# A change to a kernel

A Trainium2 kernel in raw Bass. Each change is traced through the code before it is run; then its result is given, and at the end why.

## The inputs

From the reference program:

~~~python
D_MODEL = 1024
BATCH = 1
SEQ = 512
DEPTH = 1
DEC_BATCH = 8
DEC_SEQ = 1
PAST_LEN = 2048
PAGE_SIZE = 128
HEAD_DIM = 64
D_MIX = D_MODEL
GROUP_W = D_MIX // 4
C_CONV = GROUP_W
H_NSA = GROUP_W // HEAD_DIM
H_MOBA = GROUP_W // HEAD_DIM
C_POOL = GROUP_W
CONV_W = 31
L_CMP = 32
CMP_STRIDE = 16
L_SEL = 64
N_SEL = 16
WINDOW = 512
MOBA_BLOCK = 256
MOBA_TOPK = 3
POOL_WINDOWS = (2, 4, 8, 16)
POOL_GROUPS = len(POOL_WINDOWS)
POOL_GW = C_POOL // POOL_GROUPS
POOL_MAX = max(POOL_WINDOWS)
D_FF = 4 * D_MODEL
ALPHA = (2 * DEPTH) ** 0.25
BETA = (8 * DEPTH) ** -0.25
LN_EPS = 1e-5
Q_CHUNK = 64
WIN_QBLOCK = 128
ATTN_SCALE = HEAD_DIM ** -0.5
N_CONV_IN = 2 * C_CONV
N_NSA_Q = H_NSA * HEAD_DIM
N_NSA_KV = 6 * HEAD_DIM
N_NSA_G = 3 * H_NSA
N_MOBA_IN = 3 * H_MOBA * HEAD_DIM
N_POOL_IN = C_POOL
N_IN = N_CONV_IN + N_NSA_Q + N_NSA_KV + N_NSA_G + N_MOBA_IN + N_POOL_IN
IN_SPLITS = tuple(int(s) for s in np.cumsum([N_CONV_IN, N_NSA_Q, N_NSA_KV, N_NSA_G, N_MOBA_IN]))
~~~

The reference program's inputs, by name, type and shape:

~~~text
x_prompt: float32 [1, 512, 1024]
x_sample: float32 [8, 1, 1024]
cache_moba_kv: float32 [1, 160, 128, 2, 4, 64]
cache_nsa_kv: float32 [1, 160, 128, 4, 64]
state_nsa_win: float32 [1, 8, 512, 2, 64]
state_conv: float32 [1, 8, 30, 256]
state_pool: float32 [1, 8, 15, 256]
page_table: int32 [8, 16]
w_in: float32 [1, 1024, 2188]
conv_dw: float32 [1, 31, 256]
conv_dw_b: float32 [1, 256]
conv_ln_g: float32 [1, 256]
conv_ln_b: float32 [1, 256]
conv_pw: float32 [1, 256, 256]
nsa_cmp_pos: float32 [1, 2, 32, 64]
nsa_cmp_w1: float32 [1, 2, 2048, 64]
nsa_cmp_w2: float32 [1, 2, 64, 64]
pool_w: float32 [1, 4, 64, 64]
pool_scale: float32 [1, 256]
w_out: float32 [1, 1024, 1024]
ln1_g: float32 [1, 1024]
ln1_b: float32 [1, 1024]
w_up: float32 [1, 1024, 4096]
w_down: float32 [1, 4096, 1024]
ln2_g: float32 [1, 1024]
ln2_b: float32 [1, 1024]
~~~

## The kernel

This version passes the check below. Parts that the changes do not touch are left out, as marked.

~~~python
import concourse.bass as bass
from concourse import mybir
from contextlib import ExitStack
# ... lines 4 to 9 stand in the diff
AX = mybir.AxisListType
P = 128
D = 1024
KT = D // P
T, B = 512, 8
NT = T + B
HALF = NT // 2
H, HD = 4, 64
# ... lines 18 to 21 left out
NCMP_P = T // 16 - 1
# ... lines 23 to 26 left out
NEG = -1e30
FF = 4 * D
NG = 4
QT = T // P
S_CMP, S_Q, S_KSEL, S_KWIN, S_V, S_GATE, S_CA, S_CG, S_PO, S_MQ, S_MK, S_MV = 0, 1, 3, 4, 5, 6, 7, 9, 11, 13, 15, 17
NSLOT = 19
PANEL_SLOT = [S_CMP, S_CA, S_CA + 1, S_CG, S_CG + 1, S_Q, S_Q + 1, S_PO, S_PO + 1, S_MQ, S_MQ + 1,
              S_GATE, S_KSEL, S_V, S_MK, S_MK + 1, S_MV, S_MV + 1]
NSA_PANEL = PANEL_SLOT.index(S_Q + 1)
N_IN_PANELS = len(PANEL_SLOT)
GATE_PANEL = PANEL_SLOT.index(S_GATE)
NGATE = 12
# ... lines 39 to 43 left out
for _kind, _g in (("up", 0), ("up", 1), ("down", 0), ("up", 2), ("down", 1), ("up", 3), ("down", 2), ("down", 3)):
    FFN += [(_kind, _g, _n) for _n in range(KT)]
FF0 = OUT0 + KT
# ... lines 47 to 71 stand in the diff
    tl += [("split", 0)]
    tl += [("xsplit", k) for k in range(KT)]
    def panel(i, mid=()):
        out = []
        if i + 1 < N_PANELS and i + 1 != OUT0:
            out.append(("split", i + 1))
        if i + NRAW < N_PANELS and (i >= OUT0 or i + NRAW < OUT0):
            out.append(("load_panel", i + NRAW))
        out.append(("mm", i))
# ... lines 81 to 100 stand in the diff
    pending = []
    att = 0
    M = lambda lo, hi: [s for u in range(lo, hi) for s in (("mu", u), ("mp", u - 1))]
    extras = {15: M(1, 2) + [("ctr", 0), ("zrow", 0)] + M(2, 3) + [("cimp", 0)],
              16: M(3, 4) + [("zrow", 1)] + M(4, 7),
              17: M(7, 11)}
# ... lines 107 to 114 stand in the diff
        if i == 1:
            tl.append(("load_nsa", 0))
        if i == 2:
            tl.append(("load_state", 0))
# ... lines 119 to 144 left out
    side = [("zrow", 2), ("own", 0), ("vrow", 0), ("vrow", 1), ("msplit", 0), ("msplit", 1), ("msplit", 2), ("msplit", 3)]
    for u in range(11, MU + 1):
        side += [("mu", u), ("selv", u - 11), ("mp", u - 1)]
    side += [("selv", k) for k in range(MU + 1 - 11, 4 * (B - 1))]
    side += [("stat", k) for k in range(3)] + [PAD] * PADS[0] + [("comb", 0)] + [PAD] * PADS[1] + [("comb", 1)] + [PAD] * PADS[2] + [("back", 0)] + [PAD] * PADS[3]
# ... lines 150 to 156 stand in the diff
        tl += panel(i, [("mean", 0, i - OUT0 - 1)] if i > OUT0 else [])
    tl += [("mean", 0, KT - 1), ("ln", 0)]
# ... lines 159 to 163 left out
TL = timeline()
ACC = []
for _s in TL:
    if _s[0] == "mm" and (len(_s) == 2 or _s[2] == 0):
        ACC.append(("mm", _s[1]))
    if _s[0] in ("pool", "cmean", "cvar"):
# ... lines 170 to 177 left out
    kind, n = key
# ... lines 179 to 182 left out
    return {"pool": 0, "cmean": 1, "cvar": 0, "cpw": 0}[kind]
def nread(key):
# ... lines 185 to 191 stand in the diff
        _banks = (_n % 2,)
    if _k == "mu":
# ... lines 194 to 199 stand in the diff
        _banks = (0, 1, 2)
    if _k == "mpv":
        _banks = (1, 2)
    for _b in _banks:
# ... lines 204 to 206 left out
def build(nc, a, o):
    ctx = ExitStack()
    with ctx:
        def sem(name):
            return ctx.enter_context(nc.semaphore(name))
        at = [16512]
        def place(name, shape, dt=F32, offset=None):
            size = 4
            for s in shape[1:]:
                size *= s
            if offset is None:
                offset = at[0]
                at[0] += (size + 31) // 32 * 32
            return nc.alloc_sbuf_tensor_at(name, shape, dt, offset=offset)
        o_xres = at[0]
        xres = place("xres", [P, KT, NT])
        o_op = at[0]
# ... lines 224 to 230 left out
        zT = place("zT", [P, NSLOT, NT])
        o_a = at[0]
        w1 = place("w1", [P, 16, P])
        at[0] = o_a + 16384
        nsa_ring = place("nsa_ring", [P, 2, PAGES, 192])
        o_m = at[0]
# ... lines 237 to 244 stand in the diff
        WB = place("WB", [B, 13, P], F32, o_op + 2 * NT * 4)
        hidH = [place(f"hidH{g}", [P, KT, NT], F32R, o_z + g * 2 * KT * NT * 4) for g in range(2)]
# ... lines 247 to 260 left out
        OM = place("OM", [P, MU, HD], F32, o_a)
        kcT = place("kcT", [HD, B, P])
        Pwin = place("Pwin", [P, B, P], F32, at[0] - 4096)
# ... lines 264 to 270 stand in the diff
        vc = place("vc", [P, B, HD])
        kcp = place("kcp", [P, 32])
        vcp = place("vcp", [P, HD])
        xc = place("xc", [P, 2, 8, 34], F32, o_a + 16384 + 12288)
# ... lines 275 to 277 left out
        bias = place("bias", [P, 1])
        bias_parts = place("bias_parts", [P, 2])
        gT = place("gT", [P, QT, NGATE])
# ... lines 281 to 286 left out
        ps_small = place("ps_small", [P, 32])
# ... lines 288 to 307 left out
        nmW, lW = st[:, 128:136], st[:, 136:144]
        nmM, gM, lM = st[:, 144:176], st[:, 176:208], st[:, 208:240]
# ... lines 310 to 315 stand in the diff
                 [lM.rearrange("p (b s) -> p s b", s=4)[:, k, :] for k in range(4)])
        assert at[0] <= 229344, at[0]
        psum = ctx.enter_context(nc.psum_tensor("psum", [P, 8, 512], F32))
        def acc(key):
            p = PAIR[ACC_NO[key]]
            return psum[:, 2 * p:2 * p + 2, :]
        def read(eng, key):
            eng.wait_ge(acc_read[reader(key)], nread(key))
        def bank_read(eng, k, step):
            eng.wait_ge(bfree[k], nth(k, step) + 1)
        raw_in = [sem(f"raw_in{i}") for i in range(NRAW)]
        xk_in = [sem(f"x_in{k}") for k in range(KT)]
        x_in, small_in, w1_in, ids_in = sem("x_in"), sem("small_in"), sem("w1_in"), sem("ids_in")
        nsa_in = [sem(f"nsa_in{i}") for i in range(2)]
        moba_in = [sem(f"moba_in{i}") for i in range(4)]
        win_in, selv_in, state_in = sem("win_in"), sem("selv_in"), sem("state_in")
        out_state, out_z, out_y, out_early, out_conv, out_rows = (
            sem("out_state"), sem("out_z"), sem("out_y"), sem("out_early"), sem("out_conv"), sem("out_rows"))
        xh_done, xl_done = sem("xh_done"), sem("xl_done")
        h_done, l_done, mm_done = sem("h_done"), sem("l_done"), sem("mm_done")
        acc_read = [sem("acc_read_by_scalar"), sem("acc_read_by_vector")]
        const_done = sem("const_done")
        vch, ach, pch, vtap, vln = sem("vector_chain"), sem("scalar_chain"), sem("gpsimd_chain"), sem("tap_done"), sem("ln_scaled")
        bias_in = sem("bias_in")
        xc_done, cmp_mm, cmp_t1, cmp_u, cmp_th, hid_done, kv_mm, kc_done = (
            sem("xc_done"), sem("cmp_mm"), sem("cmp_t1"), sem("cmp_u"), sem("cmp_th"), sem("hid_done"), sem("kv_mm"), sem("kc_done"))
        qn_done, qm_done = sem("qn_done"), sem("qm_done")
# ... lines 343 to 351 stand in the diff
            sem("cact"), sem("cpw_mm"), sem("cpw_done"))
        bfree = [sem(f"bank_free{k}") for k in range(4)]
        csc_mm, csc_sub, csc_exp, csc_done, ctr_mm, ctr_done, cimp_mm, sel_done = (
            sem("csc_mm"), sem("csc_sub"), sem("csc_exp"), sem("csc_done"), sem("ctr_mm"), sem("ctr_done"),
            sem("cimp_mm"), sem("sel_done"))
        win_mm, win_sub, win_exp, win_l = sem("win_mm"), sem("win_sub"), sem("win_exp"), sem("win_l")
        ms_mm, mmax, mexp, mt_mm, mpt, mp_mm, om_done = (
            sem("ms_mm"), sem("mmax"), sem("mexp"), sem("mt_mm"), sem("mpt"), sem("mp_mm"), sem("om_done"))
        stat_mm, stat_done, comb_sub, comb_exp, wb_done, back_mm, back_done = (
            sem("stat_mm"), sem("stat_done"), sem("comb_sub"), sem("comb_exp"), sem("wb_done"), sem("back_mm"),
            sem("back_done"))
        pscaled, st_mm, spt, spt2, spv_mm, md_done, mpv_mm, fin_o, fin_mm, fin_done = (
            sem("pscaled"), sem("st_mm"), sem("spt"), sem("spt2"), sem("spv_mm"), sem("md_done"), sem("mpv_mm"),
            sem("fin_o"), sem("fin_mm"), sem("fin_done"))
        mixh, mixl = sem("mixh"), sem("mixl")
# ... lines 367 to 480 left out
        def _(pe):
# ... lines 482 to 490 left out
            def panel(i, q=0, parts=1):
                key = ("mm", i)
# ... lines 493 to 496 left out
                M = P
                if i < N_IN_PANELS:
                    xh, xl = opH, opL
                    if i == GATE_PANEL:
                        M = NGATE
# ... lines 502 to 542 left out
            def sel_scores(b):
                if b >= 2:
                    pe.wait_ge(ssel_sub, b - 1)
                for j in range(4):
                    half, pg = j // 2, j % 2
# ... lines 548 to 597 stand in the diff
                if n:
                    pe.wait_ge(bfree[k], n)
                else:
                    read(pe, ACC[max(m for m in range(NACC1) if PAIR[m] == k // 2)])
            for step in TL:
# ... lines 603 to 636 left out
                elif kind == "vrow":
                    bank(n % 2, step)
                    read(pe, ("mm", PANEL_SLOT.index(S_MV + n)))
# ... lines 640 to 652 stand in the diff
                    for hf in range(2):
                        last = mm(acc(step)[:, hf, 0:HALF], vec[:, V_PO + n * P:V_PO + (n + 1) * P], pb[:, hf * HALF:(hf + 1) * HALF],
# ... lines 655 to 709 left out
                elif kind == "mu":
                    u = n
                    if u < MU:
# ... lines 713 to 716 left out
                        for hp in range(2):
                            for j in range(4):
                                last = mm(psum[32 * j:32 * j + 32, 0, 0:P], QM[:, hp, u // 4, :],
                                          moba_ring[u % 4][:, j, hp * P:(hp + 1) * P], start=(hp == 0), stop=(hp == 1),
                                          skip_group_check=True)
# ... lines 722 to 791 left out
                elif kind == "fin":
# ... lines 793 to 796 left out
                    for k, src in ((0, On), (1, Om)):
                        for c in range(2):
                            last = nc.tensor.transpose(psum[0:HD, k, c * P:(c + 1) * P], src[:, c, :], ident)
                    last.then_inc(fin_mm, 1)
                elif kind == "mean":
                    k = part[0]
# ... lines 803 to 811 stand in the diff
                    if k == KT - 1:
                        last.then_inc(ln_mm, 1)
                elif kind == "ln":
# ... lines 815 to 821 left out
        def _(act):
            fn = nc.scalar.activation
            steps = [0]
            def chain(ins):
                steps[0] += 1
                ins.then_inc(ach, 1)
                act.wait_ge(ach, steps[0])
# ... lines 829 to 831 left out
            for step in TL:
# ... lines 833 to 844 left out
                elif kind == "evac" and n < N_IN_PANELS:
                    act.wait_ge(mm_done, n + 1)
                    slot, src = PANEL_SLOT[n], acc(("mm", n))[:, :, 0:HALF]
# ... lines 848 to 894 left out
                elif kind == "zrow":
                    act.wait_ge(zr_mm, n + 1)
                    if n == 0:
                        fn(zs[:, 0, 0:NGATE], psum[0:B, 0, 0:NGATE], ACT.Copy)
                        fn(zs[:, 1:4, :], psum[0:B, 0, P:512].rearrange("p (a b) -> p a b", a=3), ACT.Copy).then_inc(bfree[0], 1)
                    else:
                        fn(zs[:, 4 * n:4 * n + 4, :], psum[0:B, n % 2, :].rearrange("p (a b) -> p a b", a=4), ACT.Copy).then_inc(bfree[n % 2], 1)
                elif kind == "vrow":
                    act.wait_ge(zc_mm, n + 3)
                    fn(Vn[:, n + 1, :, :], psum[:, n % 2, :].rearrange("p (a b) -> p a b", a=QT), ACT.Copy).then_inc(bfree[n % 2], 1)
                elif kind == "selv" and n % 2 == 1:
                    if n == 1:
                        act.wait_ge(ids_in, 16)
                        act.wait_ge(mm_done, N_IN_PANELS)
                    for p in range(n * 4, n * 4 + 4):
# ... lines 910 to 943 stand in the diff
                    fn(zview(zT[:, S_PO + n, :]), acc(step)[:, :, 0:HALF], ACT.Copy, scale=vec[:, V_PS + n:V_PS + n + 1]).then_inc(acc_read[0], 1)
                elif kind == "cmean":
# ... lines 946 to 949 left out
                elif kind == "cvar":
                    act.wait_ge(cv_mm, 1)
                    act.wait_ge(const_done, NCONSTS)
                    fn(zview(zT[:, S_CG, :]), acc(step)[:, :, 0:HALF], ACT.Sqrt, bias=epsc).then_inc(acc_read[0], 1)
                    act.wait_ge(cn_done, 1)
                    fn(zT[:, S_CG:S_CG + 2, :], yc[:, :, :], ACT.Tanh, scale=0.5).then_inc(cth, 1)
                elif kind == "cpw":
                    for m in range(2):
                        act.wait_ge(cpw_mm, m + 1)
# ... lines 959 to 969 left out
                elif kind == "mu":
                    u = n
                    if u < MU:
# ... lines 973 to 977 left out
                        fn(Pm[:, u % 2, :], psum[:, 0, 0:P], ACT.Exp, bias=nmM[:, u:u + 1],
                           accum_out=lM[:, u:u + 1]).then_inc(bfree[0], 1)
# ... lines 980 to 983 left out
                elif kind == "back":
                    act.wait_ge(back_mm, 1)
                    fn(Wt[:, :, :], psum[:, 0, 0:13 * B].rearrange("p (s b) -> p s b", b=B), ACT.Copy).then_inc(bfree[0], 1)
                    fn(g0, psum[:, 1, 0:2], ACT.Copy).then_inc(bfree[1], 1)
                elif kind == "spv" and n < B:
# ... lines 989 to 991 left out
                    fn(PTw[:, n % 2, :, :], psum[:, 2, 0:P].rearrange("p (j h) -> p j h", j=4)[:, :, 0:H], ACT.Copy).then_inc(bfree[2], 1)
                elif kind == "fin":
                    act.wait_ge(fin_mm, 1)
                    for h in range(H):
                        base = HD * (h % 2)
                        last = fn(zT[base:base + HD, S_Q + h // 2, T:NT],
                                  psum[0:HD, 0, 0:256].rearrange("p (b x) -> p b x", x=32)[:, :, h], ACT.Copy)
                    last.then_inc(bfree[0], 1)
                elif kind == "msplit":
                    if n == 0:
# ... lines 1002 to 1008 stand in the diff
                    fn(opH[:, k, :], zT[:, MIX_SLOT[k], :], ACT.Copy).then_inc(mixh, 1)
                elif kind == "evac" and n >= FF0 and FFN[n - FF0][0] == "up":
                    g, m = FFN[n - FF0][1:]
                    act.wait_ge(mm_done, n + 1)
# ... lines 1013 to 1017 left out
                    if m == 0 and g >= 2:
                        act.wait_ge(mm_done, FF0 + FFN.index(("down", g - 2, KT - 1)) + 1)
# ... lines 1020 to 1037 left out
        def _(pool):
            steps = [0]
            def chain(ins):
                steps[0] += 1
                ins.then_inc(pch, 1)
                pool.wait_ge(pch, steps[0])
# ... lines 1044 to 1047 left out
            for kind, n, *part in TL:
                if kind == "pdiff":
                    read(pool, ("mm", PANEL_SLOT.index(S_PO + 1)))
                    tt, copy = nc.gpsimd.tensor_tensor, nc.gpsimd.tensor_copy
# ... lines 1052 to 1072 left out
                    for lo, w in ((0, w0), (HD, w1_)):
                        rows = slice(lo, lo + HD)
                        chain(copy(pb[rows, T:NT], sp[rows, n, :, 15]))
                        for k in range(1, w):
# ... lines 1077 to 1089 stand in the diff
                elif kind == "evac" and n >= FF0 and FFN[n - FF0][0] == "up":
                    read(pool, ("mm", n))
                    if up_no >= 2:
                        pool.wait_ge(hid_l_done, up_no - 1)
                    nc.gpsimd.tensor_tensor(hsq[:, up_no % 2, :], relu[:, up_no % 2, :], relu[:, up_no % 2, :], ALU.mult).then_inc(sq_done, 1)
                    up_no += 1
        @block.vector
        def _(dve):
            tt, ts, stt, red = nc.vector.tensor_tensor, nc.vector.tensor_scalar, nc.vector.scalar_tensor_tensor, nc.vector.tensor_reduce
            steps = [0]
            def chain(ins):
                steps[0] += 1
                ins.then_inc(vch, 1)
                dve.wait_ge(vch, steps[0])
            def zview(ap):
                return ap.rearrange("p (a b) -> p a b", a=2)
            def spread(ap, m):
                return ap.unsqueeze(len(ap.shape)).to_broadcast(list(ap.shape) + [m])
# ... lines 1108 to 1112 left out
            for step in TL:
# ... lines 1114 to 1155 left out
                elif kind in ("qn", "qm"):
                    read(dve, ("mm", PANEL_SLOT.index(S_Q + 1) if kind == "qn" else PANEL_SLOT.index(S_MQ + 1)))
                    dve.wait_ge(const_done, NCONSTS)
                    for h in range(H):
                        base = HD * (h % 2)
# ... lines 1161 to 1174 left out
                elif kind == "taps":
                    for k, t in TAPS[n[0]:n[1]]:
                        w = vec[:, V_DW + t * CW + k:V_DW + t * CW + k + 1]
                        if k == 0:
                            ts(yc[:, t, 0:T], zc[:, t, 0:T], w, vec[:, V_DWB + t:V_DWB + t + 1], ALU.mult, ALU.add).then_inc(vtap, 1)
                        else:
                            dve.wait_ge(vtap, taps - 1)
                            stt(yc[:, t, 0:T], zc[:, t, k:k + T], w, yc[:, t, 0:T], ALU.mult, ALU.add).then_inc(vtap, 1)
                        taps += 1
                    if n[1] == len(TAPS):
                        tmp = Vn[:, 0, :, :].rearrange("p a b -> p (a b)")[:, 0:B * CW].rearrange("p (b k) -> p b k", b=B)
                        for t in range(2):
                            chain(tt(tmp, sc[:, t], spread_at(vec[:, V_DW + t * CW:V_DW + (t + 1) * CW], 1, B), ALU.mult))
                            chain(red(yc[:, t, T:NT], tmp, AX.X, ALU.add))
                            last = ts(yc[:, t, T:NT], yc[:, t, T:NT], vec[:, V_DWB + t:V_DWB + t + 1], None, ALU.add)
                        last.then_inc(conv_done, 1)
# ... lines 1191 to 1232 stand in the diff
                        last = tt(zview(yc[:, t, :]), zview(yc[:, t, :]), acc(step)[:, :, 0:HALF], ALU.subtract)
                    last.then_inc(acc_read[1], 1)
                elif kind == "cvar":
# ... lines 1236 to 1242 left out
                    stt(yc[:, :, :], zT[:, S_CG:S_CG + 2, :], 1.0, yc[:, :, :], ALU.add, ALU.mult).then_inc(cact, 1)
# ... lines 1244 to 1298 left out
                elif kind == "stat":
# ... lines 1300 to 1304 left out
                    if n == 0:
                        for k in range(4):
                            for half in range(2):
                                s = psum[0:B, k, :].rearrange("p (s j x) -> p s j x", s=4, j=4)[:, :, 2 * half:2 * half + 2, 0:H]
                                lo = half * 16 + (k % 2) * 8
# ... lines 1310 to 1428 left out
                elif kind == "fin":
                    dve.wait_ge(fin_mm, 1)
                    for h in range(H):
                        base = HD * (h % 2)
# ... lines 1433 to 1479 left out
def layouts(x):
# ... lines 1481 to 1492 left out
        for s, base in ((S_MQ, 0), (S_MK, 256), (S_MV, 512)):
# ... lines 1494 to 1499 left out
    for kind, g, n in FFN:
# ... lines 1501 to 1504 left out
    nsa = x["cache_nsa_kv"][0]
# ... lines 1506 to 1510 left out
    win = x["state_nsa_win"][0]
# ... lines 1512 to 1516 left out
    def put(at, v, rows=slice(0, P)):
        v = np.asarray(v).reshape(v.shape[0], -1)
        vec[rows, at:at + v.shape[1]] = v
    tiles = lambda v: v.reshape(-1, P).T
# ... lines 1521 to 1532 left out
    for g in range(4):
        lo = HD * (g % 2)
        put(V_PO + g // 2 * P + lo, x["pool_w"][0, g], slice(lo, lo + HD))
    def rows(v):
        v = np.pad(v, ((0, 0), (0, 1), (0, 0)))
        return f(v.transpose(2, 0, 1).reshape(2, P, B, v.shape[1]).transpose(1, 0, 2, 3))
# ... lines 1539 to 1548 stand in the diff
    for h in range(H):
        cst[:, C_HM + h] = p_ % 32 == h
# ... lines 1551 to 1595 left out
~~~

## The check

Each version is built for the chip and then run in the instruction-level simulator with its race detector on. The run must end, and the outputs must be finite and agree with the reference within bounds. A version can fail by a data race, a semaphore race, a deadlock, NaN or inf, wrong values, a read of memory that it has not written, or a refusal by the build. The simulator fills memory that was never written with NaN and refuses most reads of bytes that still belong to an earlier tile. The race detector takes semaphore waits and drains, with what follows from them, as order. Queue order serves between TensorE's matmuls and transposes, except in the row-tile case below; on another engine it does not order a compute instruction's write after an earlier compute instruction's read, whatever the distance. It also counts as data races, when nothing orders them, two engines on one PSUM bank and 32-partition quadrant, reads included; two matmuls from different row tiles of one tiling mode into one bank and quadrant; and two Pool instructions in which different Q7 cores both read or both write the same 16 partitions, the cores being counted from each operand's start partition. A wait on an engine's compute instruction covers its earlier compute instructions. Most reads of SBUF or PSUM bytes last written under another tensor's name are refused, padding included.

## Change 1, to the kernel above

~~~diff
--- before.py
+++ after.py
@@ -4,6 +4,7 @@
 import numpy as np
 F32 = mybir.dt.float32
 F32R = mybir.dt.float32r
+BF16 = mybir.dt.bfloat16
 I32 = mybir.dt.int32
 ALU = mybir.AluOpType
 ACT = mybir.ActivationFunctionType
@@ -47,25 +48,31 @@
 N_PANELS = FF0 + len(FFN)
 NRAW, NW = 3, 2
 NCONSTS = 7
-C_ID, C_CAUS, C_CMPM, C_COVER, C_DELTA, C_HM, C_INVC, C_INVW = 0, 128, 256, 380, 413, 421, 425, 457
-NCONST = 459
+C_ID, C_MASK, C_COVER, C_DELTA, C_HM, C_INVC, C_INVW, C_PICK = 0, 128, 318, 351, 359, 363, 395, 397
+NCONST = 413
+M_ID, M_CAUS, M_CMP = 0, 128, 256
 V_DW, V_DWB, V_CG, V_CB, V_PS, V_G1, V_B1, V_G2, V_B2, V_POS, V_W2, V_PW, V_PO = (
     0, 62, 64, 66, 68, 70, 78, 86, 94, 102, 134, 198, 710)
 NVEC = 966
-UNITS = [(_k, _h, _i) for _i in range(QT) for _h in range(H) for _k in ("cmp", "sel", "win")]
-UNITS += [("moba", _h, _i) for _i in range(QT) for _h in range(H)]
-NU = len(UNITS)
-NNSA = 3 * H * QT
-GROUP = [u // 3 if u < NNSA else NNSA // 3 + u - NNSA for u in range(NU)]
-NGROUP = GROUP[-1] + 1
-FIRST = [u == 0 or GROUP[u] != GROUP[u - 1] for u in range(NU)]
-LAST = [u == NU - 1 or GROUP[u] != GROUP[u + 1] for u in range(NU)]
+ROWS = [r for _i in range(QT) for r in [("cmp", 0, _i)] + [(_k, _t, _i) for _k in ("sel", "win") for _t in range(2)]]
+NR0 = len(ROWS)
+ROWS += [("moba", _t, _i) for _i in range(QT) for _t in range(2)]
+NR = len(ROWS)
+COLS = [c for _t in range(2) for c in [("cmp", _t, 0)] + [(_k, _t, _j) for _k in ("sel", "win") for _j in range(QT)]]
+COLS += [("moba", _t, _j) for _t in range(2) for _j in range(QT)]
+NC = len(COLS)
+OUTS_OF = [("nsa", 0), ("nsa", 1), ("moba", 0), ("moba", 1)]
+BRANCH = {"cmp": 0, "sel": 1, "win": 2, "moba": 3}
+def out_of(n):
+    kind, t, j = COLS[n]
+    return OUTS_OF.index(("moba" if kind == "moba" else "nsa", t))
+COL_FIRST = [n == 0 or out_of(n) != out_of(n - 1) for n in range(NC)]
+COL_LAST = [n == NC - 1 or out_of(n) != out_of(n + 1) for n in range(NC)]
 MU = B * 4
-LAG = 3
 ATT_PANEL = 15
 PAD = ("pad", 0)
-PADS = (0, 0, 0, 0, 0)
-PER_PANEL = 7
+PADS = (3, 6, 6, 0, 0)
+ROW_PIECES = (7, 7, 6)
 TAPS = [(k, t) for k in range(CW) for t in range(2)]
 def timeline():
     tl = [("load_x", 0), ("load_panel", 1), ("load_small", 0), ("load_panel", 2), ("load_w1", 0)]
@@ -81,20 +88,16 @@
         out += list(mid)
         out.append(("evac", i))
         return out
-    def spread(first, n, extras):
+    def spread(groups, extras):
         out = []
-        for q in range(n):
-            out.append(("att", first + q))
+        n = len(groups)
+        for q, g in enumerate(groups):
+            out += g
             out += [s for s in extras[q * len(extras) // n:(q + 1) * len(extras) // n] if s != PAD]
         return out
     def pieces(i, first, n, extras):
         out = [s for s in panel(i) if s[0] not in ("mm", "evac")]
-        q = 0
-        for s in spread(first, n, extras):
-            if s[0] == "att":
-                out.append(("mm", i, q, n))
-                q += 1
-            out.append(s)
+        out += spread([[("mm", i, q, n), ("row", first + q)] for q in range(n)], extras)
         return out + [("evac", i)]
     nt = 2 * CW
     taps = [0, nt // 10, nt // 5, nt // 5 + 13, nt // 5 + 26, nt // 5 + 38, nt]
@@ -107,8 +110,8 @@
     for i in range(N_IN_PANELS):
         b = i - NSA_PANEL
         if i >= ATT_PANEL:
-            tl += pieces(i, att, PER_PANEL, extras[i])
-            att += PER_PANEL
+            tl += pieces(i, att, ROW_PIECES[i - ATT_PANEL], extras[i])
+            att += ROW_PIECES[i - ATT_PANEL]
         else:
             tl += panel(i, pending)
         pending = []
@@ -150,7 +153,12 @@
     for b in range(B + 1):
         side += [PAD] * PADS[4] + [("spv", b)] + ([("load_panel", OUT0 + b - 1)] if 1 <= b <= NRAW else [])
     side += [("split", OUT0), ("mpv", 0), ("fin", 0)]
-    tl += spread(att, NU + LAG - att, side)
+    groups = [[("row", NR0 + n)] for n in range(NR - NR0)]
+    groups[0].append(("lse", 0))
+    for n in range(NC + 1):
+        groups.append(([("cq", n)] if n < NC else []) + ([("lse", 1)] if n == 1 else [])
+                      + ([("cv", n - 1)] if n else []) + ([("ao", out_of(n - 1))] if n and COL_LAST[n - 1] else []))
+    tl += spread(groups, side)
     tl += [("load_x", 1)]
     tl += [("msplit", q) for q in range(4, KT)]
     for i in range(OUT0, FF0):
@@ -185,7 +193,7 @@
     r = reader(key)
     return sum(reader(k) == r for k in ACC[:ACC_NO[key] + 1])
 USES = [[], [], [], []]
-for _s in [s for s in TL if s[0] in ("zrow", "vrow", "csc", "ctr", "cimp", "win", "mu", "mp", "stat", "back", "spv", "mpv", "fin")]:
+for _s in [s for s in TL if s[0] in ("zrow", "vrow", "csc", "ctr", "cimp", "win", "mu", "mp", "stat", "back", "spv", "mpv", "fin", "lse")]:
     _k, _n = _s
     _banks = {"csc": (0,), "ctr": (1,), "cimp": (0, 1), "win": (0, 1), "back": (0, 1), "fin": (0, 1)}.get(_k, ())
     if _k in ("zrow", "vrow"):
@@ -194,6 +202,8 @@
         _banks = ((0,) if _n < MU else ()) + ((1,) if _n >= 1 else ())
     if _k == "mp":
         _banks = (1,)
+    if _k == "lse":
+        _banks = (2 + _n,)
     if _k == "stat":
         _banks = ((0, 1, 2, 3), (0, 1, 2), (0,))[_n]
     if _k == "spv" and _n < B:
@@ -237,8 +247,7 @@
         moba_lo = place("moba_lo", [P, 2, 4, 512])
         winK = place("winK", [P, B, 256], F32, o_a)
         winV = place("winV", [P, B, 4, HD], F32, o_a + 8192)
-        PB = place("PB", [P, 2, T], F32, o_a + 16384)
-        PT = place("PT", [P, 2, T], F32, o_a + 16384 + 4096)
+        PT = place("PT", [P, 2, 2, T], F32, o_a + 16384)
         moba_hi = place("moba_hi", [P, 2, 4, 512], F32, o_a + 24576)
         moba_ring = [moba_lo[:, 0], moba_lo[:, 1], moba_hi[:, 0], moba_hi[:, 1]]
         selV = [place(f"selV{b}", [P, PAGES, HD], F32, o_raw + b * PAGES * HD * 4 if b < B - 1 else o_m) for b in range(B)]
@@ -264,7 +273,11 @@
         Vn = place("Vn", [P, 3, QT, P])
         zs = place("zs", [B, 12, P])
         cst = place("cst", [P, NCONST])
+        o_vec = at[0]
         vec = place("vec", [P, NVEC])
+        nmR = place("nmR", [P, QT, 16], F32, o_vec + (V_PW + 2) * 4)
+        lR = place("lR", [P, QT, 16], F32, o_vec + (V_PW + 2) * 4 + 256)
+        pick = place("pick", [P, 16], F32R, o_vec + (V_PW + 2) * 4 + 512)
         QNa = place("QNa", [P, B, 32])
         QNb = place("QNb", [P, B, 32])
         QM = place("QM", [P, 2, B, 32])
@@ -310,6 +323,8 @@
         nmC, lC = st[:, 240:242], st[:, 242:244]
         g0 = st[:, 244:246]
         ident = cst[:, C_ID:C_ID + P]
+        masks = cst[:, C_MASK:C_COVER].bitcast(BF16)
+        shift = place("shift", [P, 2, T], F32R, o_op + (KT + 2) * NT * 4 + 4096)
         stats = ([nmS[:, :, p] for p in range(8)] + [lS[:, :, p] for p in range(8)],
                  [nmW, lW] + [nmM.rearrange("p (b s) -> p s b", s=4)[:, k, :] for k in range(4)]
                  + [gM.rearrange("p (b s) -> p s b", s=4)[:, k, :] for k in range(4)],
@@ -343,9 +358,9 @@
         ssel_mm, ssel_sub, ssel_exp = sem("ssel_mm"), sem("ssel_sub"), sem("ssel_exp")
         glu_done, conv_done = sem("glu_done"), sem("conv_done")
         zr_mm, zr_done, zc_mm, vn_done, gate_t, gate_done = sem("zr_mm"), sem("zr_done"), sem("zc_mm"), sem("vn_done"), sem("gate_t"), sem("gate_done")
-        qk_done, max_done, exp_done, scaled, tr_done, pt_done, pv_done, o_done, r_done = (
-            sem("qk_done"), sem("max_done"), sem("exp_done"), sem("scaled"), sem("tr_done"), sem("pt_done"),
-            sem("pv_done"), sem("o_done"), sem("r_done"))
+        qk_done, max_done, exp_done, sum_done, ln_done, x_done, xt_mm, xth_done, cq_done, cexp_done, pv_done, o_done, pick_done = (
+            sem("qk_done"), sem("max_done"), sem("exp_done"), sem("sum_done"), sem("log_done"), sem("shift_done"), sem("shift_t"),
+            sem("shift_h"), sem("cq_done"), sem("cexp_done"), sem("pv_done"), sem("o_done"), sem("pick_done"))
         pool_d, pool_mm, pool_done = sem("pool_d"), sem("pool_mm"), sem("pool_done")
         cm_mm, cd_done, csq_done, cv_mm, cstd, cn_done, cth, cact, cpw_mm, cpw_done = (
             sem("cm_mm"), sem("cd_done"), sem("csq_done"), sem("cv_mm"), sem("cstd"), sem("cn_done"), sem("cth"),
@@ -548,50 +563,84 @@
                     last = mm(psum[32 * j:32 * j + 32, 6 + b % 2, :], (QNa, QNb)[half][:, b, :],
                               nsa_ring[:, b % 2, pg * 8:pg * 8 + 8, P:192], start=True, stop=True, skip_group_check=True)
                 last.then_inc(ssel_mm, 1)
-            def qk(u):
-                kind, h, i = UNITS[u]
-                if u >= 2:
-                    pe.wait_ge(exp_done, u - 1)
-                elif u == 0:
+            def row(n):
+                kind, t, i = ROWS[n]
+                b = 4 + 2 * (n % 2)
+                if n >= 2:
+                    pe.wait_ge(exp_done, n - 1)
+                elif n == 0:
                     pe.wait_ge(gate_t, 1)
+                    pe.wait_ge(vn_done, 1)
+                if kind == "cmp":
+                    for s in range(2):
+                        for e in range(2):
+                            base = HD * e
+                            mm(psum[:, b + e, s * NCMP_P:(s + 1) * NCMP_P], zT[base:base + HD, S_Q + s, i * P:(i + 1) * P],
+                               kcp[base:base + HD, 0:NCMP_P], start=True, stop=False, skip_group_check=True)
+                    for e in range(2):
+                        for s in range(2):
+                            last = mm(psum[:, b + e, s * NCMP_P:(s + 1) * NCMP_P], masks[:, M_ID:M_ID + P],
+                                      masks[:, M_CMP + i * NCMP_P:M_CMP + (i + 1) * NCMP_P], start=False, stop=True, skip_group_check=True)
                 else:
-                    pe.wait_ge(vn_done, 1)
-                base = HD * (h % 2)
-                n = NCMP_P if kind == "cmp" else P * (i + 1)
-                if kind == "moba":
-                    q, k = zT[base:base + HD, S_MQ + h // 2, i * P:(i + 1) * P], zT[base:base + HD, S_MK + h // 2, 0:n]
+                    m = P * (i + 1)
+                    sq, sk = {"sel": (S_Q, S_KSEL), "win": (S_Q, S_KWIN), "moba": (S_MQ, S_MK + t)}[kind]
+                    for e in range(2):
+                        base = HD * e
+                        mm(psum[:, b + e, 0:m], zT[base:base + HD, sq + t, i * P:(i + 1) * P], zT[base:base + HD, sk, 0:m],
+                           start=True, stop=False, skip_group_check=True)
+                    for e in range(2):
+                        last = mm(psum[:, b + e, m - P:m], masks[:, M_ID:M_ID + P], masks[:, M_CAUS:M_CAUS + P],
+                                  start=False, stop=True, skip_group_check=True)
+                last.then_inc(qk_done, 1)
+            def col(n):
+                kind, t, j = COLS[n]
+                if n:
+                    pe.wait_ge(cexp_done, n)
                 else:
-                    q = zT[base:base + HD, S_Q + h // 2, i * P:(i + 1) * P]
-                    k = kcp[base:base + HD, 0:n] if kind == "cmp" else zT[base:base + HD, S_KSEL if kind == "sel" else S_KWIN, 0:n]
-                mm(psum[:, 4 + u % 2, 0:n], q, k, start=True, stop=True).then_inc(qk_done, 1)
-            def tr(u):
-                kind, h, i = UNITS[u]
-                pe.wait_ge(scaled, u + 1)
-                if u:
-                    pe.wait_ge(pt_done, u)
-                if kind == "cmp":
-                    nc.tensor.transpose(psum[0:NCMP_P, 6, 0:P], PB[:, u % 2, 0:NCMP_P], ident).then_inc(tr_done, 1)
-                    return
-                for j in range(i + 1):
-                    last = nc.tensor.transpose(psum[:, 6, j * P:(j + 1) * P], PB[:, u % 2, j * P:(j + 1) * P], ident)
-                last.then_inc(tr_done, 1)
-            def pv(u):
-                kind, h, i = UNITS[u]
-                pe.wait_ge(pt_done, u + 1)
-                if kind == "moba":
-                    bank_read(pe, h // 2, ("vrow", h // 2))
-                g = GROUP[u]
-                if FIRST[u] and g >= 2:
-                    pe.wait_ge(o_done, g - 1)
-                base = HD * (h % 2)
-                out = psum[base:base + HD, 7, 0:P]
-                if kind == "cmp":
-                    last = mm(out, vcp[0:NCMP_P, :], PT[0:NCMP_P, u % 2, 0:P], start=True, stop=False, skip_group_check=True)
-                else:
-                    src, off = {"sel": (0, 0), "win": (0, HD), "moba": (1 + h // 2, base)}[kind]
-                    for j in range(i + 1):
-                        last = mm(out, Vn[:, src, j, off:off + HD], PT[:, u % 2, j * P:(j + 1) * P],
-                                  start=(FIRST[u] and j == 0), stop=(LAST[u] and j == i), skip_group_check=True)
+                    pe.wait_ge(exp_done, NR)
+                    bank_read(pe, 2, ("lse", 0))
+                    pe.wait_ge(pick_done, 1)
+                if kind == "moba" and (t, j) == (0, 0):
+                    bank_read(pe, 3, ("lse", 1))
+                lo = 0 if kind == "cmp" else j * P
+                keys = NCMP_P if kind == "cmp" else P
+                out = [psum[0:keys, 4 + e, 0:T - lo] for e in range(2)]
+                sq, sk = {"cmp": (S_Q, 0), "sel": (S_Q, S_KSEL), "win": (S_Q, S_KWIN), "moba": (S_MQ, S_MK + t)}[kind]
+                for e in range(2):
+                    base = HD * e
+                    k = kcp[base:base + HD, 0:NCMP_P] if kind == "cmp" else zT[base:base + HD, sk, lo:lo + P]
+                    mm(out[e], k, zT[base:base + HD, sq + t, lo:T], start=True, stop=False, skip_group_check=True)
+                for e in range(2):
+                    r = (0 if kind == "moba" else H * BRANCH[kind]) + 2 * t + e
+                    mm(out[e], pick[:, r:r + 1].to_broadcast([P, keys]), shift[:, int(kind == "moba"), lo:T],
+                       start=False, stop=False, skip_group_check=True)
+                for e in range(2):
+                    if kind == "cmp":
+                        for i in range(QT):
+                            last = mm(out[e][:, i * P:(i + 1) * P], masks[:, M_CMP + i * NCMP_P:M_CMP + (i + 1) * NCMP_P],
+                                      masks[:, M_ID:M_ID + P], start=False, stop=True, skip_group_check=True)
+                    else:
+                        last = mm(out[e][:, 0:P], masks[:, M_CAUS:M_CAUS + P], masks[:, M_ID:M_ID + P],
+                                  start=False, stop=True, skip_group_check=True)
+                last.then_inc(cq_done, 1)
+            def pv(n):
+                kind, t, j = COLS[n]
+                pe.wait_ge(cexp_done, n + 1)
+                if kind == "moba" and COL_FIRST[n]:
+                    bank_read(pe, t, ("vrow", t))
+                if COL_FIRST[n] and out_of(n) >= 2:
+                    pe.wait_ge(o_done, out_of(n) - 1)
+                lo = 0 if kind == "cmp" else j * P
+                keys = NCMP_P if kind == "cmp" else P
+                for e in range(2):
+                    base = HD * e
+                    if kind == "cmp":
+                        v = vcp[0:keys, :]
+                    else:
+                        src, off = {"sel": (0, 0), "win": (0, HD), "moba": (1 + t, base)}[kind]
+                        v = Vn[:, src, j, off:off + HD]
+                    last = mm(psum[base:base + HD, 6 + t, lo:T], v, PT[0:keys, n % 2, e, 0:T - lo],
+                              start=COL_FIRST[n], stop=COL_LAST[n], skip_group_check=True)
                 last.then_inc(pv_done, 1)
             def bank(k, step):
                 n = nth(k, step)
@@ -640,13 +689,19 @@
                     for t in range(QT):
                         last = nc.tensor.transpose(psum[:, n % 2, t * P:(t + 1) * P], zT[:, S_MV + n, t * P:(t + 1) * P], ident)
                     last.then_inc(zc_mm, 1)
-                elif kind == "att":
-                    if n < NU:
-                        qk(n)
-                    if 2 <= n < NU + 2:
-                        tr(n - 2)
-                    if n >= 3:
-                        pv(n - 3)
+                elif kind == "row":
+                    row(n)
+                elif kind == "lse":
+                    bank(2 + n, step)
+                    pe.wait_ge(x_done, n + 1)
+                    lo, hi = ((0, NGATE), (NGATE, 16))[n]
+                    for i in range(QT):
+                        last = nc.tensor.transpose(psum[0:hi - lo, 2 + n, i * P:(i + 1) * P], nmR[:, i, lo:hi], ident)
+                    last.then_inc(xt_mm, 1)
+                elif kind == "cq":
+                    col(n)
+                elif kind == "cv":
+                    pv(n)
                 elif kind == "pool":
                     acc_wait(step)
                     pe.wait_ge(pool_d, n + 1)
@@ -803,9 +858,8 @@
                     m = ("mm", (OUT0 if n == 0 else N_PANELS - KT) + k)
                     read(pe, m)
                     if n == 0 and k == 0:
-                        pe.wait_ge(exp_done, NU)
-                        pe.wait_ge(pt_done, NU)
-                        pe.wait_ge(o_done, NGROUP)
+                        pe.wait_ge(cexp_done, NC)
+                        pe.wait_ge(o_done, len(OUTS_OF))
                     for hf in range(2):
                         last = mm(psum[:, 4 + hf, 0:HALF], mean1024[:, :], xres[:, k, hf * HALF:(hf + 1) * HALF],
                                   start=(k == 0), stop=(k == KT - 1))
@@ -910,34 +964,35 @@
                         v = act.value_load(page_ids[0:1, p:p + 1])
                         act.dma_start(selV[p // PAGES][:, p % PAGES, :],
                                       a["selv_pages"][bass.ds(v, 1)].rearrange("a p n -> (a p) n")).then_inc(selv_in, 16)
-                elif kind == "att":
-                    if n < NU:
-                        u = n
-                        ukind, h, i = UNITS[u]
-                        m = NCMP_P if ukind == "cmp" else P * (i + 1)
-                        act.wait_ge(max_done, u + 1)
-                        if u >= 2:
-                            act.wait_ge(tr_done, u - 1)
-                            act.wait_ge(r_done, u - 1)
-                        fn(PB[:, u % 2, 0:m], psum[:, 4 + u % 2, 0:m], ACT.Exp, bias=ps_small[:, u % 2:u % 2 + 1],
-                           accum_out=ps_small[:, 4 + u % 2:5 + u % 2]).then_inc(exp_done, 1)
-                    if 2 <= n < NU + 2:
-                        u = n - 2
-                        ukind, h, i = UNITS[u]
-                        act.wait_ge(tr_done, u + 1)
-                        if u >= 2:
-                            act.wait_ge(pv_done, u - 1)
-                        if ukind == "cmp":
-                            fn(PT[0:NCMP_P, u % 2, 0:P], psum[0:NCMP_P, 6, 0:P], ACT.Copy).then_inc(pt_done, 1)
-                        else:
-                            fn(PT[:, u % 2, 0:P * (i + 1)], psum[:, 6, 0:P * (i + 1)], ACT.Copy).then_inc(pt_done, 1)
-                    if n >= 3 and LAST[n - 3]:
-                        u = n - 3
-                        ukind, h, i = UNITS[u]
-                        base = HD * (h % 2)
-                        slot = (S_MQ if ukind == "moba" else S_Q) + h // 2
-                        act.wait_ge(pv_done, u + 1)
-                        fn(zT[base:base + HD, slot, i * P:(i + 1) * P], psum[base:base + HD, 7, 0:P], ACT.Copy).then_inc(o_done, 1)
+                elif kind == "row":
+                    rkind, t, i = ROWS[n]
+                    b = 4 + 2 * (n % 2)
+                    act.wait_ge(max_done, n + 1)
+                    for e in range(2):
+                        for s in range(2 if rkind == "cmp" else 1):
+                            c = H * BRANCH[rkind] + 2 * (s if rkind == "cmp" else t) + e
+                            bank_ = psum[:, b + e, s * NCMP_P:(s + 1) * NCMP_P] if rkind == "cmp" else psum[:, b + e, 0:P * (i + 1)]
+                            last = fn(bank_, bank_, ACT.Exp, bias=nmR[:, i, c:c + 1], accum_out=lR[:, i, c:c + 1])
+                    last.then_inc(exp_done, 1)
+                elif kind == "lse":
+                    lo, hi = ((0, NGATE), (NGATE, 16))[n]
+                    act.wait_ge(sum_done, n + 1)
+                    fn(lR[:, :, lo:hi], lR[:, :, lo:hi], ACT.Ln).then_inc(ln_done, 1)
+                    act.wait_ge(xt_mm, n + 1)
+                    if n == 0:
+                        act.wait_ge(pick_done, 1)
+                    fn(shift[0:hi - lo, n, :], psum[0:hi - lo, 2 + n, :], ACT.Copy).then_inc(xth_done, 1)
+                elif kind == "cq":
+                    ckind, t, j = COLS[n]
+                    act.wait_ge(cq_done, n + 1)
+                    if n >= 2:
+                        act.wait_ge(pv_done, n - 1)
+                    keys, m = (NCMP_P, T) if ckind == "cmp" else (P, T - j * P)
+                    fn(PT[0:keys, n % 2, :, 0:m], psum[0:keys, 4:6, 0:m], ACT.Exp).then_inc(cexp_done, 1)
+                elif kind == "ao":
+                    key, t = OUTS_OF[n]
+                    act.wait_ge(pv_done, max(q for q in range(NC) if out_of(q) == n) + 1)
+                    fn(zT[:, (S_Q if key == "nsa" else S_MQ) + t, 0:T], psum[:, 6 + t, :], ACT.Copy).then_inc(o_done, 1)
                 elif kind == "pool":
                     act.wait_ge(pool_mm, n + 1)
                     act.wait_ge(out_early, 32)
@@ -1002,7 +1057,7 @@
                         act.wait_ge(mm_done, N_IN_PANELS)
                         read(act, ACC[NACC1 - 1])
                     if n == 4:
-                        act.wait_ge(o_done, NGROUP)
+                        act.wait_ge(o_done, len(OUTS_OF))
                         bank_read(act, 0, ("fin", 0))
                         bank_read(act, 1, ("fin", 0))
                     k = MIX_ORDER[n]
@@ -1077,13 +1132,7 @@
                             chain(tt(pb[rows, T:NT], pb[rows, T:NT], sp[rows, n, :, 15 - k], ALU.add))
                     chain(nc.gpsimd.tensor_scalar(pb[:, T:NT], pb[:, T:NT], cst[:, C_INVW + n:C_INVW + n + 1], None, ALU.mult))
                     tt(pb[:, :], pb[:, :], x, ALU.subtract).then_inc(pool_d, 1)
-                if kind == "att" and 1 <= n <= NU:
-                    u = n - 1
-                    ukind, h, i = UNITS[u]
-                    m = NCMP_P if ukind == "cmp" else P * (i + 1)
-                    pool.wait_ge(r_done, u + 1)
-                    nc.gpsimd.tensor_scalar(PB[:, u % 2, 0:m], PB[:, u % 2, 0:m], ps_small[:, 8 + u % 2:9 + u % 2], None, ALU.mult).then_inc(scaled, 1)
-                elif kind == "ln" and n == 0:
+                if kind == "ln" and n == 0:
                     for k in range(KT):
                         pool.wait_ge(vln, k + 1)
                         nc.gpsimd.tensor_scalar(xres[:, k, :], lnt[:, k % 4, :], vec[:, V_B1 + k:V_B1 + k + 1], None, ALU.add).then_inc(ln_n, 1)
@@ -1191,42 +1240,39 @@
                 elif kind == "zcols":
                     dve.wait_ge(gate_t, 1)
                     ts(gT[:, :, :], gT[:, :, :], 0.5, 0.5, ALU.mult, ALU.add).then_inc(gate_done, 1)
-                elif kind == "att":
-                    if n < NU:
-                        u = n
-                        ukind, h, i = UNITS[u]
-                        bk = psum[:, 4 + u % 2, :]
-                        nm = ps_small[:, u % 2:u % 2 + 1]
-                        dve.wait_ge(qk_done, u + 1)
-                        if ukind == "cmp":
-                            chain(tt(bk[:, 0:NCMP_P], bk[:, 0:NCMP_P], cst[:, C_CMPM + i * NCMP_P:C_CMPM + (i + 1) * NCMP_P], ALU.add))
-                            if u >= 2:
-                                dve.wait_ge(exp_done, u - 1)
-                            chain(red(nm, bk[:, 0:NCMP_P], AX.X, ALU.max, negate=True))
-                            ts(nm, nm, 1e20, None, ALU.min).then_inc(max_done, 1)
-                        else:
-                            m = P * (i + 1)
-                            chain(tt(bk[:, m - P:m], bk[:, m - P:m], cst[:, C_CAUS:C_CAUS + P], ALU.add))
-                            if u >= 2:
-                                dve.wait_ge(exp_done, u - 1)
-                            red(nm, bk[:, 0:m], AX.X, ALU.max, negate=True).then_inc(max_done, 1)
-                    if 1 <= n <= NU:
-                        u = n - 1
-                        ukind, h, i = UNITS[u]
-                        l, r = ps_small[:, 4 + u % 2:5 + u % 2], ps_small[:, 8 + u % 2:9 + u % 2]
-                        dve.wait_ge(exp_done, u + 1)
-                        if u >= 2:
-                            dve.wait_ge(scaled, u - 1)
-                        if ukind == "cmp":
-                            chain(ts(l, l, 1e-30, None, ALU.max))
-                        if ukind == "moba":
-                            nc.vector.reciprocal(r, l).then_inc(r_done, 1)
-                        else:
-                            if u == 0:
-                                dve.wait_ge(gate_done, 1)
-                            c = {"cmp": 0, "sel": H, "win": 2 * H}[ukind] + h
-                            chain(nc.vector.reciprocal(r, l))
-                            ts(r, r, gT[:, i, c:c + 1], None, ALU.mult).then_inc(r_done, 1)
+                elif kind == "row":
+                    rkind, t, i = ROWS[n]
+                    b = 4 + 2 * (n % 2)
+                    dve.wait_ge(qk_done, n + 1)
+                    if n == 0:
+                        dve.wait_ge(cpw_mm, 2)
+                    if rkind == "cmp":
+                        nm = nmR[:, i, 0:H]
+                        s = psum[:, b:b + 2, 0:2 * NCMP_P].rearrange("p e (s c) -> p e s c", s=2)
+                        chain(red(nm.rearrange("p (s e) -> p e s", e=2), s, AX.X, ALU.max, negate=True))
+                        ts(nm, nm, 1e20, None, ALU.min).then_inc(max_done, 1)
+                    else:
+                        c = H * BRANCH[rkind] + 2 * t
+                        red(nmR[:, i, c:c + 2], psum[:, b:b + 2, 0:P * (i + 1)], AX.X, ALU.max, negate=True).then_inc(max_done, 1)
+                elif kind == "lse":
+                    lo, hi = ((0, NGATE), (NGATE, 16))[n]
+                    L = lR[:, :, lo:hi]
+                    if n == 0:
+                        dve.wait_ge(mm_done, N_IN_PANELS)
+                        nc.vector.tensor_copy(pick[:, :], cst[:, C_PICK:C_PICK + 16])
+                        ts(shift[:, :, :].rearrange("p a b -> p (a b)"), spread(cst[:, C_PICK], 2 * T), 0.0, None, ALU.mult).then_inc(pick_done, 1)
+                        chain(ts(gT[:, :, :], gT[:, :, :], 1e-30, None, ALU.max))
+                        chain(nc.vector.reciprocal(gT[:, :, :], gT[:, :, :]))
+                    dve.wait_ge(exp_done, (NR0, NR)[n])
+                    if n == 0:
+                        chain(ts(L, L, 1e-30, None, ALU.max))
+                        tt(L, L, gT[:, :, :], ALU.mult).then_inc(sum_done, 1)
+                    else:
+                        ts(L, L, 1e-30, None, ALU.max).then_inc(sum_done, 1)
+                    dve.wait_ge(ln_done, n + 1)
+                    tt(nmR[:, :, lo:hi], nmR[:, :, lo:hi], L, ALU.subtract).then_inc(x_done, 1)
+                    dve.wait_ge(xth_done, n + 1)
+                    tt(shift[32:32 + hi - lo, n, :], psum[0:hi - lo, 2 + n, :], shift[0:hi - lo, n, :].bitcast(F32), ALU.subtract).then_inc(bfree[2 + n], 1)
                 elif kind == "cmean":
                     dve.wait_ge(cm_mm, 1)
                     for t in range(2):
@@ -1539,10 +1585,13 @@
     cst = np.zeros((P, NCONST), np.float32)
     p_ = np.arange(P)
     cst[:, C_ID:C_ID + P] = np.eye(P)
-    cst[:, C_CAUS:C_CAUS + P] = np.where(p_[None, :] <= p_[:, None], 0.0, NEG)
-    for i in range(QT):
-        last = 16 * np.arange(NCMP_P) + 31
-        cst[:, C_CMPM + i * NCMP_P:C_CMPM + (i + 1) * NCMP_P] = np.where(last[None, :] <= (i * P + p_)[:, None], 0.0, NEG)
+    last = 16 * np.arange(NCMP_P) + 31
+    masks = [np.eye(P), np.where(p_[None, :] <= p_[:, None], 0.0, NEG)]
+    masks += [np.where(last[None, :] <= (i * P + p_)[:, None], 0.0, NEG) for i in range(QT)]
+    high = (np.concatenate(masks, 1).astype(np.float32).view(np.uint32) >> 16).astype(np.uint16)
+    cst[:, C_MASK:C_COVER] = np.ascontiguousarray(high).view(np.float32)
+    for row in range(16):
+        cst[[row, 32 + row], C_PICK + row] = 1.0
     j, s = np.arange(NCMP)[:, None], np.arange(NSELB)[None, :]
     cst[0:NCMP, C_COVER:C_COVER + NSELB] = (j * 16 < (s + 1) * 64) & (j * 16 + 32 > s * 64)
     cst[0:B, C_DELTA:C_DELTA + B] = np.eye(B)
~~~

### Trace

1. The diff, in order.
- Constants: BF16 is added; `C_MASK` replaces the two mask fields of `cst`, `C_PICK` is added, `NCONST` becomes 413. UNITS give way to ROWS and COLS.
- Timeline: ("att") becomes ("row"), ("lse"), ("cq"), ("cv"), ("ao"). USES gains `lse` on banks 2 and 3.
- Placement: PB goes; PT becomes [P,2,2,T]. nmR, lR and pick lie over `vec`; shift lies over the `o_op` area.
- Semaphores: renamed set with sum_done, ln_done, x_done, xt_mm, xth_done, cq_done, cexp_done, pick_done.
- PE: `row` (banks 4 to 7), `col` (4, 5), `pv` (6, 7), `lse` transposes (2, 3).
- ACT: exp in place in PSUM, Ln, shift copy, PT exp, output copy. Pool loses its scaling. DVE: row maxima and the lse arithmetic.
- Host: masks packed as bf16 halves; pick rows.

2. Constants. 128 + 190 = 318 for C_COVER; 190 fp32 words are 380 bf16, and 128 + 128 + 4·31 = 380. Then 351, 359, 363, 395, 397 and 413 follow. The high 16 bits of 0, 1 and -1e30 are finite, and the view from `M_CMP` at 256 ends at 380. These agree.

3. Aliases over `vec`. nmR begins at float 200, lR at 264, pick at 328 and ends at 344, all inside V_PW (198 to 710). Can the pointwise weights still be in use? At row 0 DVE does `dve.wait_ge(cpw_mm, 2)`, and both cpw matmul groups have then signalled. lR is written by ACT only after max_done, and pick by DVE later. That closes it. Only written columns are read: row maxima fill c = 0 to 11 over the NSA rows and 12 to 15 over moba.

4. shift starts at 10·2080 + 4096 = 24896 bytes past o_op and is 4096 long. DVE zeroes all 128 partitions after `mm_done, N_IN_PANELS`, before `pick_done`. The zeroed rows matter because `pick` contracts over 128 partitions; all are written under the name shift. ACT waits pick_done before its copy of rows 0 to 11, and DVE adds the low part in rows 32 to 43 after xth_done. What else occupies those bytes stands in left-out lines.

5. lse ordering. Does the chain cycle? DVE signals sum_done after exp_done 20; ACT does Ln and signals ln_done; DVE subtracts and signals x_done; PE transposes and signals xt_mm; ACT copies and signals xth_done; DVE writes the remainder and frees bank 2. Each engine meets these in that order, and lse 0 stands after row 20, so the needed exps precede it. lse 1 follows cq 1, which needs only lse 0 (`bank_read(pe, 2, ("lse", 0))`). No cycle.

6. col and pv. cq 0 waits exp_done 28, so banks 4 to 7 are free of rows; cq n waits cexp_done n, so bank pair 4, 5 has been drained. PT half n % 2 is rewritten only after pv_done n-1, which is pv n-2. Bank 6 for moba waits o_done 1, bank 7 waits o_done 2. `ao` overwrites queries of pair t only after the last pv of that output, which follows all its cq steps. For accumulation, each 64-partition half of a bank gets one start=True per output over the first column unit, which covers 0:T (cmp, or moba j=0), then start=False. In `col` each out[e] is one bank: one start, then pick and mask parts added. Sound.

7. Row tiles. In `row`, e=0 contracts partitions 0 to 63 into bank b, e=1 partitions 64 to 127 into bank b+1, so two row tiles of one mode never share a bank. The masks contract 128 partitions, another mode. Row n waits exp_done n-1, which covers row n-2 in the same banks. Row 1's first use of banks 6 and 7 has no wait of its own in `row`; the earlier readers of those banks are left out.

8. The accumulation flags in the cmp row, run by hand for n=0, i=0, b=4. The first four matmuls are:
- s=0 e=0: bank 4, columns 0:31, start=True.
- s=0 e=1: bank 5, columns 0:31, start=True.
- s=1 e=0: bank 4, columns 31:62, start=True.
- s=1 e=1: bank 5, columns 31:62, start=True.
Then masks with start=False go to bank 4 columns 0:31 and 31:62, and likewise bank 5. Does the second start disturb the first group? The Trainium skill's PSUM page states that a first_mm clears the written bits over the whole 2 KiB bank on the quadrants it writes, whichever columns it names, and that a matmul without it overwrites where the bit is clear. So after the third matmul, the bits of bank 4 columns 0:31 are clear while their data stays. The mask matmul `start=False` on these columns therefore overwrites: the scores of head 0 (s=0, e=0) vanish and the bare mask remains. Columns 31:62 still have set bits and add rightly. Bank 5 goes the same way, for head 1 (s=0, e=1).

9. Does that matter downstream? DVE takes the maximum of bank 4 columns 0:31, which holds only 0 or -1e30, so nmR is 0 where any key is visible, and ACT's sum is just the number of visible keys. shift becomes -ln(count / gate). `col` computes the true scores in its own cleanly accumulated banks and exponentiates score + shift, so the weights are gate·exp(s)/count in place of gate·exp(s)/Σexp(s). In query rows 31 to 46, where one compressed key is visible, the weight is exp(s) and not 1. This repeats for all four cmp rows, i = 0 to 3. Rows with no visible key keep nm = 1e20 and give exp of a hugely negative number, 0, so nothing becomes NaN there; the fault is finite.

10. The sel, win and moba rows: one start per bank, over 0:m, then the mask adds on the last 128 columns with bits set. They are unaffected. For m = 512 one bank is filled exactly.

11. Operand checks. DVE's remainder takes one PSUM and one SBUF input, so there is no quadrant mismatch between two SBUF inputs; Pool no longer touches the path; the bf16 masks and the fp32 scores are separate matmuls that only meet in fp32 PSUM.

12. Weighing. The cleared bits at `start=True` for s=1 occur on every schedule, with no race and no refusal, because the PE order is fixed. The unresolved bank 6/7 and shift neighbours are possible but unshown. The forecast is a finite but wrong softmax denominator for two of the four compressed-attention heads over the 512-token sequence, exceeding the bounds unless those scores happen to be near zero.

Verdict before the run: it gives wrong values (chance of passing: 9 in 100).

### Result

The version passed the check.

## Why change 1 passed

A near version failed with a data race:

~~~text
PsumBankConflict: PSUM bank conflict (core 0): PE WRITE(psum) and the earlier PE WRITE(psum) both use PSUM bank 5, partitions 0-31, and nothing orders them: the earlier instruction is PE instruction #1532 and engine PE is only synchronized with PE instructions through #1526. PSUM collision: two Tensor Engine matmuls from different row tiles (stationary operands at SBUF partitions 64 and 0, tiling mode 64x128) write the same PSUM bank quadrant (partitions 0-127 and 0-127) without ordering. The PE array runs different row tiles of one tiling mode concurrently; on trn2 this is NRT error 1004 (PSUM_COLLISION) at 4 or more fp32 columns per matmul and silently wrong sums at 1-2 columns.
[cut]
~~~

From that version to this one:

~~~diff
--- before.py
+++ after.py
@@ -278,5 +278,5 @@
         nmR = place("nmR", [P, QT, 16], F32, o_vec + (V_PW + 2) * 4)
         lR = place("lR", [P, QT, 16], F32, o_vec + (V_PW + 2) * 4 + 256)
-        pick = place("pick", [48, 16], F32R, o_vec + (V_PW + 2) * 4 + 512)
+        pick = place("pick", [P, 16], F32R, o_vec + (V_PW + 2) * 4 + 512)
         QNa = place("QNa", [P, B, 32])
         QNb = place("QNb", [P, B, 32])
@@ -325,5 +325,5 @@
         ident = cst[:, C_ID:C_ID + P]
         masks = cst[:, C_MASK:C_COVER].bitcast(BF16)
-        shift = place("shift", [48, 2, T], F32R, o_op + (KT + 2) * NT * 4 + 4096)
+        shift = place("shift", [P, 2, T], F32R, o_op + (KT + 2) * NT * 4 + 4096)
         stats = ([nmS[:, :, p] for p in range(8)] + [lS[:, :, p] for p in range(8)],
                  [nmW, lW] + [nmM.rearrange("p (b s) -> p s b", s=4)[:, k, :] for k in range(4)]
@@ -613,5 +613,5 @@
                 for e in range(2):
                     r = (0 if kind == "moba" else H * BRANCH[kind]) + 2 * t + e
-                    mm(out[e], pick[:, r:r + 1].to_broadcast([48, keys]), shift[:, int(kind == "moba"), lo:T],
+                    mm(out[e], pick[:, r:r + 1].to_broadcast([P, keys]), shift[:, int(kind == "moba"), lo:T],
                        start=False, stop=False, skip_group_check=True)
                 for e in range(2):
@@ -1260,6 +1260,6 @@
                     if n == 0:
                         dve.wait_ge(mm_done, N_IN_PANELS)
-                        nc.vector.tensor_copy(pick[:, :], cst[0:48, C_PICK:C_PICK + 16])
-                        ts(shift[:, :, :].rearrange("p a b -> p (a b)"), spread(cst[0:48, C_PICK], 2 * T), 0.0, None, ALU.mult).then_inc(pick_done, 1)
+                        nc.vector.tensor_copy(pick[:, :], cst[:, C_PICK:C_PICK + 16])
+                        ts(shift[:, :, :].rearrange("p a b -> p (a b)"), spread(cst[:, C_PICK], 2 * T), 0.0, None, ALU.mult).then_inc(pick_done, 1)
                         chain(ts(gT[:, :, :], gT[:, :, :], 1e-30, None, ALU.max))
                         chain(nc.vector.reciprocal(gT[:, :, :], gT[:, :, :]))
~~~

The riskiest place is `col`. For e=1 the score matmul takes its stationary operand from partitions 64 to 127 and writes bank 5, and the `pick` matmul then accumulates into that same bank. In the near version `to_broadcast([48, keys])` started at partition 0, and its message names "stationary operands at SBUF partitions 64 and 0, tiling mode 64x128" in bank 5. So 48 rows took a 64-row tile, and the two matmuls were different row tiles of one mode. Likely pair: the e=1 score and its `pick` matmul; the 0-127 outputs point to a 128-key column.

The passing lines contract all P partitions: `pick[:, r:r + 1].to_broadcast([P, keys])`. The modes then differ, and the deciding rule, in the check and the message, concerns one tiling mode. The Trainium skill's PSUM page gives the same rule for the chip. The added rows are harmless: `cst` is zero there in the pick columns, and `shift` is zeroed before `pick_done`.

The repeated `start=True` in the cmp row did not fail the check. The prints do not show why: either values stayed within bounds, or the simulator clears less than the PSUM page says (not run).

The trace in hindsight. Steps 9 and 12 turned a doubt into a verdict. From step 8's "overwrites where the bit is clear" they assumed an error beyond the bounds, but took no size of the compressed scores: exp(s)/count differs little from exp(s)/Σexp(s) when s is small. Step 12 named that exception and still forecast wrong values. The printed code gives no score sizes, so only the doubt was justified. By the skill page the concern stands for a chip and the passing version has those lines; the simulator pass does not settle it.

Step 7 examined row tiles in `row` only, and step 6 called `col` "Sound" without them. The place to test was `mm(out[e], pick[:, r:r + 1].to_broadcast([P, keys])`, which follows a score matmul from `base = HD * e` into one bank. Step 4 noted the 128-row contraction but saw only its need for zeros, not that it keeps the matmul out of the 64-row mode.

To carry over. When matmuls of different contraction heights accumulate into one PSUM bank, compare row tile and tiling mode for each pair, and check that padded rows hold zeros. Before forecasting wrong values from cleared written-bits, estimate the error against the bounds.
